# A change to a kernel

A Trainium2 kernel in Tile. Each change is traced through the code before it is run; then its result is given, and at the end why.

## The inputs

From the reference program:

~~~python
D_MODEL = 1024
BATCH = 1
SEQ = 512
DEPTH = 1
DEC_BATCH = 8
DEC_SEQ = 4
PAST_LEN = 4096
PAGE_SIZE = 128
MIX_WIDTH = D_MODEL
RET_WIDTH = MIX_WIDTH // 2
CONV_WIDTH = MIX_WIDTH - RET_WIDTH
RET_HEADS = 4
RET_DK = RET_WIDTH // RET_HEADS
RET_DV = RET_WIDTH // RET_HEADS
RET_CHUNK = 128
ROPE_BASE = 10000.0
CONV_K = 31
IN_WIDTH = 4 * RET_WIDTH + 2 * CONV_WIDTH
PEER_HEADS = 8
N_KEYS = 128
N_EXPERTS = N_KEYS * N_KEYS
PEER_DQ = 256
PEER_TOPK = 16
PEER_BLOCK = 128
ALPHA = (2.0 * DEPTH) ** 0.25
BETA = (8.0 * DEPTH) ** -0.25
LN_EPS = 1e-5
kernel_name = "hymba_retnet_conformer_peer_step"
_drawn_inputs = setup_inputs
def setup_inputs(seed: int = 0) -> dict:
    key = jax.random.key(seed)
    ks = jax.random.split(key, 24)
    def nrm(k, shape, scale):
        return jax.random.normal(k, shape, jnp.float32) * scale
    s_in = D_MODEL ** -0.5
    w_in = jnp.concatenate([
        nrm(ks[0], (DEPTH, D_MODEL, RET_WIDTH), s_in),
        nrm(ks[1], (DEPTH, D_MODEL, RET_WIDTH), s_in),
        nrm(ks[2], (DEPTH, D_MODEL, RET_WIDTH), s_in * BETA),
        nrm(ks[3], (DEPTH, D_MODEL, RET_WIDTH), s_in),
        nrm(ks[4], (DEPTH, D_MODEL, CONV_WIDTH), s_in),
        nrm(ks[5], (DEPTH, D_MODEL, CONV_WIDTH), s_in),
    ], axis=-1)
    return {
        "x_prompt": nrm(ks[6], (BATCH, SEQ, D_MODEL), 1.0),
        "x_sample": nrm(ks[7], (DEC_BATCH, DEC_SEQ, D_MODEL), 1.0),
        "state_retention": nrm(ks[8], (DEPTH, DEC_BATCH, RET_HEADS, RET_DK, RET_DV), 0.3),
        "cache_conv": nrm(ks[9], (DEPTH, DEC_BATCH, CONV_K - 1, CONV_WIDTH), 0.5),
        "w_in": w_in,
        "b_in": nrm(ks[10], (DEPTH, IN_WIDTH), 0.02),
        "dw_kernel": nrm(ks[11], (DEPTH, CONV_K, CONV_WIDTH), CONV_K ** -0.5),
        "dw_bias": nrm(ks[12], (DEPTH, CONV_WIDTH), 0.02),
        "conv_ln_g": 1.0 + nrm(ks[13], (DEPTH, CONV_WIDTH), 0.02),
        "conv_ln_b": nrm(ks[14], (DEPTH, CONV_WIDTH), 0.02),
        "w_out": nrm(ks[15], (DEPTH, MIX_WIDTH, D_MODEL), MIX_WIDTH ** -0.5 * BETA),
        "ln1_g": 1.0 + nrm(ks[16], (DEPTH, D_MODEL), 0.02),
        "ln1_b": nrm(ks[17], (DEPTH, D_MODEL), 0.02),
        "w_query": nrm(ks[18], (DEPTH, D_MODEL, PEER_HEADS * PEER_DQ), s_in),
        "sub_keys_1": nrm(ks[19], (DEPTH, PEER_HEADS, N_KEYS, PEER_DQ // 2), (PEER_DQ // 2) ** -0.5),
        "sub_keys_2": nrm(ks[20], (DEPTH, PEER_HEADS, N_KEYS, PEER_DQ // 2), (PEER_DQ // 2) ** -0.5),
        "peer_u": nrm(ks[21], (DEPTH, N_EXPERTS, D_MODEL), s_in),
        "peer_v": nrm(ks[22], (DEPTH, N_EXPERTS, D_MODEL), BETA * PEER_HEADS ** -0.5),
        "ln2_g": 1.0 + nrm(ks[23], (DEPTH, D_MODEL), 0.02),
        "ln2_b": nrm(jax.random.fold_in(key, 99), (DEPTH, D_MODEL), 0.02),
    }
def setup_inputs(seed=0):
    import zlib
    import numpy as np
    out = dict(_drawn_inputs(seed))
    spreads = {}
    factors = {'dw_bias': 4.716,
     'conv_ln_g': 18.189,
     'conv_ln_b': 35.664,
     'ln2_g': 23.428,
     'ln2_b': 23.394}
    for name, (base, spread) in spreads.items():
        noise = np.random.default_rng([zlib.crc32(name.encode()), seed]).standard_normal(out[name].shape)
        drawn = base * np.exp(spread * noise) if base else spread * noise
        out[name] = __import__('jax').numpy.asarray(drawn.astype(out[name].dtype))
    for name, factor in factors.items():
        out[name] = (out[name] * factor).astype(out[name].dtype)
    return out
~~~

## The kernel

This version passes the check below. Parts that the changes do not touch are left out, as marked.

~~~python
from contextlib import ExitStack
import numpy as np
import concourse.bass as bass
import concourse.tile as tile
from concourse import mybir
from concourse._compat import with_exitstack
F32 = mybir.dt.float32
F32R = mybir.dt.float32r
BF = mybir.dt.bfloat16
I32 = mybir.dt.int32
U32 = mybir.dt.uint32
I16 = mybir.dt.int16
AF = mybir.ActivationFunctionType
OP = mybir.AluOpType
AX = mybir.AxisListType
PSUM = bass.MemoryType.PSUM
D = 1024
NP, NS = 512, 32
NT = NP + NS
SB, SQ = 8, 4
H, DH, C = 4, 128, 128
CW, CK = 512, 31
PH, NK, TK = 8, 128, 16
PAST = 4096
ALPHA = 2.0 ** 0.25
EPS = 1e-5
NR = NT - 128
NG2 = NS + 128
ND = NR - NG2
TB = 8
KX = 60
UV = 4
FREE = 20
EG = (32, 20, 44, 32)
E0S = (0, 32, 52, 96)
ROWS = [(a, TK // (a + 1)) for a in range(TK)]
NCAND = sum(n for _, n in ROWS)
def _consts():
    f = np.float32
    parts = {}
    pos = np.concatenate([np.arange(128), PAST + np.tile(np.arange(SQ), SB), np.arange(128, NP)]).astype(f)
    inv = (f(10000.0) ** (-np.arange(0, DH, 2, dtype=f) / f(DH))).astype(f)
    ang = (pos[None, :] * inv[:, None]).astype(f)
    cos, sin = np.cos(ang).astype(f), np.sin(ang).astype(f)
    parts["cos"] = np.concatenate([cos, cos], 0)
    parts["sin"] = np.concatenate([-sin, sin], 0)
    lg = np.log(1.0 - 2.0 ** (-5.0 - np.arange(H)))
    i = np.arange(C)
    mp = (i[:, None] <= i[None, :])[:, None, :] * (DH ** -0.5) * np.exp(-(i + 1.0)[:, None] * lg)[:, :, None]
    parts["mask_p"] = mp.reshape(128, -1)
    s = np.arange(NS)
    si, sb = s % SQ, s // SQ
    ms = ((sb[:, None] == sb[None, :]) & (si[:, None] <= si[None, :]))[:, None, :] * (DH ** -0.5)
    ms = ms * np.exp(-(si + 1.0)[:, None] * lg)[:, :, None]
    z = np.zeros((128, H * NS))
    z[:NS] = ms.reshape(NS, -1)
    parts["mask_s"] = z
    parts["kc_p"] = (DH ** -0.5) * np.exp((C - 1.0 - i)[:, None] * lg)
    parts["gq_p"] = np.exp((i + 1.0)[:, None] * lg)
    parts["gq2_p"] = np.exp(2 * (i + 1.0)[:, None] * lg)
    for n, v in (("kc_s", (DH ** -0.5) * np.exp((SQ - 1.0 - si)[:, None] * lg)),
                 ("gq_s", np.exp((si + 1.0)[:, None] * lg)), ("gq2_s", np.exp(2 * (si + 1.0)[:, None] * lg)),
                 ("blk", (sb[:, None] == np.arange(SB)[None, :]) * 1.0)):
        z = np.zeros((128, v.shape[1]))
        z[:NS] = v
        parts[n] = z
    parts["ident"] = np.eye(128)
    parts["perm"] = np.eye(128)[(np.arange(128) + 64) % 128]
    parts["onesm"] = np.full((128, 128), 1.0 / CW)
    late = ("ident",)
    off, arr = {}, []
    for part in (0, 1):
        names = [n for n in parts if (n in late) == bool(part)]
        cols = 0
        for n in names:
            off[n] = (part, cols, parts[n].shape[1])
            cols += parts[n].shape[1]
        arr.append(np.concatenate([parts[n].astype(f) for n in names], 1))
    return arr, off
(CONST, CONST2), COFF = _consts()
GAMMA = [1.0 - 2.0 ** (-5.0 - h) for h in range(H)]
@with_exitstack
def tile_step(ctx: ExitStack, tc: tile.TileContext, a, o):
    nc = tc.nc
    V, S, T, G = nc.vector, nc.scalar, nc.tensor, nc.gpsimd
    per = ctx.enter_context(tc.tile_pool(name="per", bufs=1))
    gp = ctx.enter_context(tc.tile_pool(name="gp", bufs=3))
    gw = ctx.enter_context(tc.tile_pool(name="gw", bufs=3))
    wps, right = ExitStack(), ExitStack()
    wp = wps.enter_context(tc.tile_pool(name="wp", bufs=4, side="right", reuse_waits="tile"))
    sel = [right.enter_context(tc.tile_pool(name="sel", bufs=2, side="right"))]
    dr = ctx.enter_context(tc.tile_pool(name="dr", bufs=1, space=bass.MemoryType.DRAM))
    front = ExitStack()
    gx = front.enter_context(tc.tile_pool(name="gx", bufs=1, reuse_waits="tile"))
    fe = front.enter_context(tc.tile_pool(name="fe", bufs=1, reuse_waits="tile"))
    wk = front.enter_context(tc.tile_pool(name="wk", bufs=2, reuse_waits="tile"))
    ps = front.enter_context(tc.tile_pool(name="ps", bufs=5, space=PSUM, reuse_waits="tile"))
    ps0 = front.enter_context(tc.tile_pool(name="ps0", bufs=3, space=PSUM, reuse_waits="tile"))
    banks = [ps0]
    turn = [0]
    def mmps():
        turn[0] += 1
        return banks[turn[0] % len(banks)].tile([128, 512], F32, name="mm")
    xt_v = a["xT"]
    lead2 = gp.tile([128, 2048], F32, name="g")
    xT0 = lead2[:, 0:8 * 160].rearrange("p (k t) -> p k t", k=8)
    cst = [fe.tile([128, CONST.shape[1]], F32, name="cst"), per.tile([128, CONST2.shape[1]], F32, name="cst2")]
    def cc(n):
        part, c, w = COFF[n]
        return cst[part][:, c:c + w]
    cols = per.tile([128, 24 + 12 + 4 * CK], F32, name="cols")
    nc.scalar.dma_start(cols, a["cols"])
# ... lines 113 to 115 left out
    def load_w(view, c0, places=(), after=None):
        ws = []
        for q in range(2):
            w = wp.tile([128, 8, 256], F32, name="w") if not places or places[q] is None else places[q]
            load = nc.sync.dma_start(w, view[c0 // 256 + q])
            if after is not None:
                behind(load, after)
            ws.append(w)
        return ws
    def load_win(blk):
        return load_w(a["w_in"], blk * 512)
    blk = fe.tile([128, 8 * (NR - NS) + 8 * NR], F32, name="blk")
    kept = [blk[:, j * 2048:(j + 1) * 2048].rearrange("p (k e) -> p k e", k=8) for j in range(3)]
    W0 = {5: kept[0:2]}
    for k in (slice(0, 4), slice(4, 8)):
        nc.sync.dma_start(xT0[:, k], xt_v[:, k, 0:160])
        nc.sync.dma_start(kept[0][:, k], a["w_in"][10, :, k])
    nc.sync.dma_start(kept[1], a["w_in"][11])
    def bc_row(name, src, n, pool=per, q=nc.scalar, after=None):
        t = pool.tile([128, n], F32, name=name)
        load = q.dma_start(t, bass.AP(tensor=src.tensor, offset=src.offset, ap=[[0, 128], [1, n]]))
        if after is not None:
            behind(load, after)
        return t
    ident, perm, onesm = cc("ident"), cc("perm"), cc("onesm")
    def behind(ins, other):
        tc.add_manual_dep(ins.ins, other.ins.name, mybir.DependencyInfo(
            mybir.DependencyClass.NoSync, mybir.DependencyReason.DATA), reason="order")
    def small(name, shape, dt=F32, bufs=2):
        return wk.tile(shape, dt, name=name, bufs=bufs)
    iot = per.tile([128, NK, 2], BF, name="iot")
    G.iota(iot, pattern=[[1, NK], [0, 2]], base=0, channel_multiplier=0, allow_small_or_imprecise_dtypes=True)
    row = per.tile([128, NK], BF, name="row")
    G.iota(row, pattern=[[1, NK]], base=0, channel_multiplier=0, allow_small_or_imprecise_dtypes=True)
    mhalf = per.tile([128, 1], F32, name="mhalf")
    G.memset(mhalf, -0.5)
    eps_c = per.tile([128, 1], F32, name="eps_c")
    G.memset(eps_c, EPS)
    def rsqrt(dst, var):
        G.tensor_scalar(dst, var, EPS, None, op0=OP.add)
        G.tensor_tensor(dst, dst, mhalf[:dst.shape[0]].to_broadcast(list(dst.shape)), op=OP.pow)
    def pick(name, shape, dt=F32, bufs=2):
        return sel[0].tile(shape, dt, name=name, bufs=bufs)
    u_p = fe.tile([128, 4, CK - 1 + NP], F32, name="u_p")
    G.memset(u_p[:, :, 0:CK - 1], 0.0)
    u_s = fe.tile([128, 4, SB, CK - 1 + SQ], F32, name="u_s")
    Rst = fe.tile([128, H, DH], F32, name="Rst")
    def project(w, m, xT, c0, n):
        p = mmps()
        for k in range(8):
            T.matmul(p[:, :n], w[m // 2][:, k, (m % 2) * 128:(m % 2 + 1) * 128], xT[:, k, c0:c0 + n],
                     start=(k == 0), stop=(k == 7))
        return p[:, :n]
    def rope(w, blk, xT, n, col0, outs):
        def turn_head(h):
            pm = mmps()
            for c0, c1, dst in outs:
                A = dst[:, h]
                T.matmul(pm[:, c0:c1], perm, A, start=True, stop=True)
                B = small("ropeB", [128, 416], bufs=1)[:, :c1 - c0]
                V.tensor_mul(B, pm[:, c0:c1], cc("sin")[:, col0 + c0:col0 + c1])
                V.tensor_mul(A, A, cc("cos")[:, col0 + c0:col0 + c1])
                V.tensor_add(A, A, B)
# ... lines 179 to 186 left out
        turn_head(last)
        return ins
    def glu(wcg, wca, xT, n, p0, s0=None):
        for m in range(4):
# ... lines 191 to 195 left out
            L = n if s0 is None else s0
            V.scalar_tensor_tensor(u_p[:, m, CK - 1 + p0:CK - 1 + p0 + L], p[:, 0:L], bca, sg[:, 0:L],
                                   op0=OP.add, op1=OP.mult)
            if s0 is not None:
                c = slice(s0, s0 + NS)
                V.scalar_tensor_tensor(u_s[:, m, :, CK - 1:], p[:, c].rearrange("p (b i) -> p b i", b=SB), bca,
                                       sg[:, c].rearrange("p (b i) -> p b i", b=SB), op0=OP.add, op1=OP.mult)
    def silu_gate(w, xT, n, outs, table):
        for m in range(4):
            p = project(w, m, xT, 0, n)
            b = b_col[:, 12 + m:13 + m]
            if table:
                for c0, c1, dst in outs:
                    S.activation(dst[:, m], p[:, c0:c1], AF.Silu, bias=b)
                continue
            sg = small("sg", [128, 416], bufs=1)
            S.activation(sg[:, :n], p, AF.Sigmoid, bias=b)
            for c0, c1, dst in outs:
                V.scalar_tensor_tensor(dst[:, m], p[:, c0:c1], b, sg[:, c0:c1], op0=OP.add, op1=OP.mult)
# ... lines 215 to 228 left out
    def conv_s(y):
        yp = y.rearrange("p m (b i) -> p m b i", b=SB)
        for k in range(CK):
            w = dw[:, :, k].unsqueeze(2).unsqueeze(3).to_broadcast([128, 4, SB, SQ])
            if k == 0:
                V.tensor_tensor(yp, u_s[:, :, :, 0:SQ], w, op=OP.mult)
                V.tensor_tensor(y, y, dwb.unsqueeze(2).to_broadcast([128, 4, NS]), op=OP.add)
                continue
            t = small("tap_s", [128, 4, SB, SQ], bufs=1)
            V.tensor_tensor(t, u_s[:, :, :, k:k + SQ], w, op=OP.mult)
            V.tensor_add(yp, yp, t)
    def conv_norm(y, n):
# ... lines 241 to 252 left out
        for m in range(4):
            last = V.tensor_mul(y[:, m, :n], y[:, m, :n], rs[:, :n])
            S.activation(y[:, m, :n], y[:, m, :n], AF.Silu, bias=cg_b[:, m:m + 1], scale=cg_g[:, m:m + 1])
        return last
    bv, steps = [None], {}
    def project_v(w, xT, c0, n, v=None, after=None):
        p = mmps()
        for q in range(2):
            for k in range(8):
                mm = T.matmul(p[:n, q * 256:(q + 1) * 256], xT[:, k, c0:c0 + n], w[q][:, k, :], start=(k == 0),
                              stop=(k == 7))
                if after is not None:
                    behind(mm, after)
        if v is None:
            v = fe.tile([128, 512], F32, name="v", bufs=4)
        V.tensor_add(v[:n], p[:n], bv[0][:n])
        return v
    def head_norm(po, n, kind):
        st = small("hst", [128, H, 6])
# ... lines 272 to 279 left out
        nb = small("hnb", [128, H])
        steps[kind] = V.scalar_tensor_tensor(nb[:n], mv[:n, :, 0], -1.0, rs[:n], op0=OP.mult, op1=OP.mult)
        on = small("on", [128, 512])
        for h in range(H):
            S.activation(on[:n, h * DH:(h + 1) * DH], po[:n, h * DH:(h + 1) * DH], AF.Identity,
                         bias=nb[:n, h:h + 1], scale=rs[:n, h:h + 1])
        return on
    def gate_heads(on, n, gT, c0):
        pt = mmps().rearrange("p (h t) -> p h t", h=H)
        for h in range(H):
            T.transpose(pt[:, h, :n], on[:n, h * DH:(h + 1) * DH], ident[:n, :n])
        V.tensor_mul(gT[:, :, c0:c0 + n], gT[:, :, c0:c0 + n], pt[:, :, :n])
    def k_tokens(kT, c0, n, kind):
        pt = mmps()
        kt = small("ktok", [128, 512], bufs=1)
        for h in range(H):
            T.transpose(pt[:n, h * DH:(h + 1) * DH], kT[:, h, c0:c0 + n], ident)
        for h in range(H):
            S.activation(kt[:n, h * DH:(h + 1) * DH], pt[:n, h * DH:(h + 1) * DH], AF.Copy,
                         scale=cc("kc_" + kind)[:n, h:h + 1])
        return kt
    def scores(qT, kT, c0):
        pa = mmps()
        for h in range(H):
            T.matmul(pa[:, h * 128:(h + 1) * 128], kT[:, h, c0:c0 + C], qT[:, h, c0:c0 + C], start=True, stop=True)
        sc = small("sc", [128, 512])
        V.tensor_mul(sc, pa, cc("mask_p"))
        return sc
    def attend(chunk, sc, qT, v, c0):
        po = mmps()
        for h in range(H):
            hs = slice(h * DH, (h + 1) * DH)
            T.matmul(po[:, hs], sc[:, h * 128:(h + 1) * 128], v[:, hs], start=True, stop=(chunk == 0))
            if chunk:
                T.matmul(po[:, hs], qT[:, h, c0:c0 + C], Rst[:, h], start=False, stop=True)
        return po
    def advance(chunk, kt, v):
        pk = mmps()
        for h in range(H):
            hs = slice(h * DH, (h + 1) * DH)
            T.matmul(pk[:, hs], kt[:, hs], v[:, hs], start=True, stop=True)
        if chunk == 0:
            S.activation(Rst.rearrange("p h d -> p (h d)"), pk, AF.Copy)
        else:
            for h in range(H):
                V.scalar_tensor_tensor(Rst[:, h], Rst[:, h], float(GAMMA[h] ** C), pk[:, h * DH:(h + 1) * DH],
# ... lines 326 to 328 left out
    def retain_s(qT, kT, v, gT, after):
        n = NS
        pa = mmps()
        for h in range(H):
            behind(T.matmul(pa[:n, h * n:(h + 1) * n], kT[:, h, 0:n], qT[:, h, 0:n], start=True, stop=True), after)
        sc = small("sc", [128, 512])
        V.tensor_mul(sc[:n, :H * n], pa[:n, :H * n], cc("mask_s")[:n])
        kt = k_tokens(kT, 0, n, "s")
        po = mmps()
        for h in range(H):
            T.matmul(po[:, h * n:(h + 1) * n], v[:n, h * DH:(h + 1) * DH], sc[:n, h * n:(h + 1) * n],
                     start=(h == 0), stop=False, skip_group_check=True)
        room = keys_or_scratch()
        for b in range(0, SB, 2):
# ... lines 343 to 352 left out
            for h in range(H):
                pk = mmps()[:, 0:256]
                for j in range(2):
                    T.matmul(pk[:, j * DH:(j + 1) * DH], kt[:n, h * DH:(h + 1) * DH], vx[j][:n, h * DH:(h + 1) * DH],
                             start=True, stop=True)
                V.scalar_tensor_tensor(r0[:, :, h], r0[:, :, h], float(GAMMA[h] ** SQ),
                                       pk.rearrange("p (b e) -> p b e", b=2), op0=OP.mult, op1=OP.add)
            nc.sync.dma_start(o[4][0, b:b + 2].rearrange("b h d e -> d b h e"), r0)
        oT = small("oT", [128, 128], bufs=1)
        S.activation(oT[:, :H * n], po[:, :H * n], AF.Copy)
        pt = mmps()
        for h in range(H):
            T.transpose(pt[:n, h * DH:(h + 1) * DH], oT[:, h * n:(h + 1) * n], ident)
        on = head_norm(pt, n, "s")
        gate_heads(on, n, gT, 0)
    def caches():
        p = mmps()
        for m in range(4):
            T.transpose(p[:CK - 1, m * 128:(m + 1) * 128], u_p[:, m, NP:NP + CK - 1], ident)
        t = small("on", [128, 512])
        S.activation(t[:CK - 1], p[:CK - 1], AF.Copy)
        nc.sync.dma_start(o[3][0, 0], t[:CK - 1])
        un = small("oT", [128, 128], bufs=1)
        V.tensor_copy(un[:, :4 * NS].rearrange("p (m b i) -> p m b i", m=4, b=SB), u_s[:, :, :, CK - 1:])
        p = mmps()
        for m in range(4):
            T.transpose(p[:NS, m * 128:(m + 1) * 128], un[:, m * NS:(m + 1) * NS], ident)
        t = small("on", [128, 512])
        S.activation(t[:NS], p[:NS], AF.Copy)
        for b in range(SB):
            nc.sync.dma_start(o[5][0, b, CK - 1 - SQ:], t[b * SQ:(b + 1) * SQ])
        behind(nc.sync.dma_start(o[5][0, :, 0:CK - 1 - SQ], a["cache_conv"][0, :, SQ:]), lastk)
    def layer_norm(t, n, g, b, src=None, table=False):
        st = gw.tile([128, 2, 6], F32, name="lst", bufs=3)
        mv = gw.tile([128, 2], F32, name="lmv", bufs=3)
        halves = [slice(q * 512, (q + 1) * 512) for q in range(2)]
        for q, c in enumerate(halves):
            V.bn_stats(st[:n, q], src[q][:n] if src else t[:n, c])
        V.bn_aggr(mv[:n], st[:n])
        rs = gw.tile([128, 1], F32, name="lrs", bufs=3)
        if table:
            S.activation(rs[:n], mv[:n, 1:2], AF.Sqrt, bias=eps_c[:n])
        else:
            rsqrt(rs[:n], mv[:n, 1:2])
        cs = halves if src else [slice(0, D)]
        for q, c in enumerate(cs):
            V.scalar_tensor_tensor(t[:n, c], src[q][:n] if src else t[:n, c], mv[:n, 0:1], g[:n, c],
                                   op0=OP.subtract, op1=OP.mult)
        if table:
            V.reciprocal(rs[:n], rs[:n])
        for c in cs:
            steps["ln"] = V.scalar_tensor_tensor(t[:n, c], t[:n, c], rs[:n], b[:n, c], op0=OP.mult, op1=OP.add)
    bv[0] = bc_row("b_v", a["b_in"][:, 1024:1536], 512, fe)
    def residual(bank, xT, blocks, c0):
        for j, k in enumerate(blocks):
            T.matmul(bank[:, j * 128:(j + 1) * 128], xT[:, k, c0:c0 + 128], scaled, start=(j == 0), stop=False,
                     skip_group_check=True)
    def mix_mm(n, gT, y, c0, wo, xT=None):
        banks_ = [mmps(), mmps()]
# ... lines 412 to 414 left out
        for src, k0 in ((y, 4), (gT, 0)):
            for q in range(2):
                for s in range(2):
                    for k in range(4):
                        last = T.matmul(banks_[q][:n, s * 256:(s + 1) * 256], src[:, k, c0:c0 + n],
                                        wo[q * 2 + s][:, k0 + k, :], start=(xT is None and k0 == 4 and s == 0 and k == 0),
                                        stop=(k0 == 0 and s == 1 and k == 3), skip_group_check=True)
        return banks_, last
    def mix_norm(x1, n, x1T, c0, src=None):
        layer_norm(x1, n, ln1[0], ln1[1], src)
        for q in range(2):
            pt = mmps().rearrange("p (k t) -> p k t", k=4)
            for k in range(4):
                last = T.transpose(pt[:, k, :n], x1[:n, (q * 4 + k) * 128:(q * 4 + k + 1) * 128], ident[:n, :n])
            S.activation(x1T[:, q * 4:q * 4 + 4, c0:c0 + n], pt[:, :, :n], AF.Copy)
        return last
    def keys_or_scratch():
        return sel[0].tile([128, 2 * D], F32, name="keys", bufs=1)
    keys = []
    def load_keys(q=nc.scalar, after=None):
        keys[:] = [keys_or_scratch().rearrange("p (h s k) -> p h s k", h=PH, s=2)]
        load = q.dma_start(keys[0], a["keysT"])
        if after is not None:
            behind(load, after)
    def top16(dst, idx, s, w):
        first = V.max(dst[:, 0:8], s)
        V.max_index(idx[:, 0:8], dst[:, 0:8], s)
        V.match_replace(s, dst[:, 0:8], s, -3.0e38)
        V.max(dst[:, 8:16], s)
        V.max_index(idx[:, 8:16], dst[:, 8:16], s)
        return first
    def retrieve(q_of, hs, w, r, E, gate, e0, later=None):
        n, nh = w * r, len(hs)
        vf = pick("vf", [128, 2, nh, 2, TK])
        vv, fi = vf[:, 0], vf[:, 1]
        iu = pick("iu", [128, nh, 2, TK], U32)
        for j, hh in enumerate(hs):
            p = mmps()
            for b in range(r):
                for s in range(2):
                    T.matmul(p[b * w:(b + 1) * w, s * NK:(s + 1) * NK], q_of(hh * r + b, s), keys[0][:, hh * r + b, s],
                             start=True, stop=True)
            sb = pick("score", [128, 2, NK])
            S.activation(sb[:n].rearrange("p s k -> p (s k)"), p[:n, :2 * NK], AF.Copy)
            for s in range(2):
                first = top16(vv[:n, j, s], iu[:n, j, s], sb[:n, s], NK)
                if later:
                    later(first)
        V.tensor_copy(fi[:n], iu[:n])
        V.tensor_scalar(fi[:n, :, 1], fi[:n, :, 1], float(NK), None, op0=OP.mult)
        cand = pick("cand", [128, 2, nh, NCAND], bufs=1)
        both, src = cand.rearrange("p q h c -> p (q h) c"), vf.rearrange("p q h s k -> p (q h) s k")
        off = 0
# ... lines 468 to 497 left out
    gx2, fence, held = [], [], {}
    def hold(k, ins):
        held[k] = ins
    def gather(x1, idx, gate, acc, slots):
        for k in slots:
            spare = gx if x1 is x1_0 and k < KX else (gx2[0] if gx2 and len(slots) == 128 else None)
            t = (spare if spare is not None and k % 4 == 3 else gp).tile([128, 2 * D], F32, name="g")
            G.indirect_dma_start(out=t, out_offset=None, in_=a["uv"],
                                 in_offset=bass.IndirectOffsetOnAxis(ap=idx[:, k:k + 1], axis=0))
            act = gw.tile([128, 2], F32, name="act")
            dot = V.scalar_tensor_tensor(t[:, :D], t[:, :D], 1.0, x1, op0=OP.mult, op1=OP.mult, accum_out=act[:, 0:1])
            if x1 is x1_0:
                for k0, ins in held.items():
                    if k >= k0:
                        behind(dot, ins)
            if fence and (len(slots) == 128 or k >= FREE):
                behind(dot, fence[0])
            wgt = gw.tile([128, 1], F32, name="wgt")
            S.activation(act[:, 1:2], act[:, 0:1], AF.Gelu)
            S.activation(wgt, act[:, 1:2], AF.Copy, scale=gate[:, k:k + 1])
            v = t[:, D:]
            if k == slots[0]:
                S.activation(acc, v, AF.Copy, scale=wgt)
            else:
                V.scalar_tensor_tensor(acc, v, wgt, acc, op0=OP.mult, op1=OP.add)
            yield
    def finish(x1, f, n, dsts, t, table=False):
        for q in range(2):
            c = slice(q * 512, (q + 1) * 512)
            V.scalar_tensor_tensor(t[:n, c], x1[:n, c], ALPHA, f[q][:n], op0=OP.mult, op1=OP.add)
        layer_norm(t, n, ln2[0], ln2[1], table=table)
        for p0, p1, dst in dsts:
            nc.sync.dma_start(dst, t[p0:p1])
    def run(*gens):
        live = list(gens)
        while live:
            for g in list(live):
                for _ in range(g[1]):
                    if next(g[0], "end") == "end":
                        live.remove(g)
                        break
    x1_0 = per.tile([128, D], F32, name="x1_0")
    x1_dram = dr.tile([NG2, D], F32, name="x1_dram")
    E0 = per.tile([128, PH, TK], F32, name="E0")
    GT0 = per.tile([128, PH, TK], F32, name="GT0")
    I0 = per.tile([128, PH * TK], I32, name="I0")
    acc0 = per.tile([128, D], F32, name="acc")
    GSP = {"s": (32, 4), "b": (128, 1)}
    Eg, GTg, Ig = {}, {}, {}
    for g, (w_, r_) in GSP.items():
        Eg[g] = per.tile([128, PH // r_, TK], F32, name=f"E{g}")
        GTg[g] = per.tile([128, PH // r_, TK], F32, name=f"GT{g}")
        Ig[g] = per.tile([128, PH // r_ * TK], I32, name=f"I{g}")
    e1T = per.tile([128, ND], F32, name="e1T")
    e2T = per.tile([128, ND], BF, name="e2T")
    gtT = per.tile([128, 3, ND], BF, name="gtT")
    n = NR
    lead = gp.tile([128, 4, 4, 128], F32, name="g")
    y0, q0, k0, g0 = (lead[:, q] for q in range(4))
    qT, kT, gT, y = (blk[:, c0:c0 + 4 * w].rearrange("p (h t) -> p h t", h=4) for c0, w in (
        (0, n - NS), (4 * (n - NS), n - NS), (8 * (n - NS), n), (8 * (n - NS) + 4 * n, n)))
    s_ = slice(0, NS)
    samples = fe.tile([128, 4, 4, NS], F32, name="samples")
    yS, qS, kS, gS = (samples[:, q] for q in range(4))
# ... lines 562 to 565 left out
    W0[2] = load_w(a["w_in"], 2 * 512, [t.rearrange("p (k e) -> p k e", k=8) for t in (
        gx.tile([128, 2 * D], F32, name="g"), per.tile([128, 8 * n], F32, name="x1T")[:, 0:2 * D])])
# ... lines 568 to 579 left out
    on = head_norm(po, C, "p")
    silu_gate(load_win(3), xT0, 160, both(g0, gS), True)
    gate_heads(on, C, g0, 0)
    ln1 = [bc_row("lng", a["ln1_g"], D, q=nc.gpsimd, after=lastq), bc_row("lnb", a["ln1_b"], D, q=nc.gpsimd, after=lastq)]
    load_keys(nc.gpsimd, lastk)
    wo = load_w(a["w_out"], 0) + load_w(a["w_out"], 512, [kept[2], None], lastq)
    x1T0 = gp.tile([128, 8, 128], F32, name="g")
    xr = fe.tile([128, D], F32, name="xr0")
    behind(nc.gpsimd.dma_start(xr, a["x"][0:128]), lastq)
    pm, last = mix_mm(128, g0, y0, 0, wo)
    vs = [project_v(W0[2], xT0, 128, NS, after=last)]
    for q in range(2):
        c = slice(q * 512, (q + 1) * 512)
        V.scalar_tensor_tensor(x1_0[:, c], xr[:, c], ALPHA, pm[q], op0=OP.mult, op1=OP.add)
    scaled = per.tile([128, 128], F32, name="scaled")
# ... lines 595 to 598 left out
    xT = per.tile([128, 8, n], F32, name="x1T")
# ... lines 600 to 603 left out
    for h0 in range(0, PH, 2):
        w = load_w(a["w_query"], h0 * 256)
        qq = small("qe", [128, 4, 128], bufs=1)
        for hs in ([h0], [h0 + 1]) if h0 == 0 else ([h0, h0 + 1],):
            for h in hs:
                for s in range(2):
                    m = (h - h0) * 2 + s
                    S.activation(qq[:, m], project(w, m, x1T0, 0, 128), AF.Copy)
            retrieve(lambda h, s: qq[:, (h - h0) * 2 + s], hs, 128, 1, E0, GT0, hs[0], led and (lambda ins: behind(ins, led[0])))
            ss = slice(hs[0] * TK, (hs[-1] + 1) * TK)
            c = V.tensor_copy(I0[:, ss], E0.rearrange("p h k -> p (h k)")[:, ss])
            led = led or [c]
    conv_s(yS)
    retain_s(qS, kS, vs[0], gS, last0)
    banks[:] = [ps]
    r = slice(NS, n)
    wcg, wca = W0[5], load_win(4)
    glu(wcg, wca, xT, n - NS, 128)
# ... lines 622 to 629 left out
    def retain(c):
        c0 = C * (c - 1)
        sc = scores(qT, kT, c0)
        kt = k_tokens(kT, c0, C, "p")
        po = attend(c, sc, qT, vs[c], c0)
        advance(c, kt, vs[c])
        ons[c] = head_norm(po, C, "p")
    retain(1)
    retain(2)
    hold(48, steps["p"])
    banks[:] = [ps]
    silu_gate(wg, xT, n - NS, [(0, n - NS, gT[:, :, r])], False)
    wo = load_w(a["w_out"], 0) + load_w(a["w_out"], 512)
    S.activation(y[:, :, s_], yS, AF.Copy)
    hold(50, conv_norm(y, n))
    S.activation(gT[:, :, s_], gS, AF.Copy)
    banks[:] = [ps, ps, ps0, ps, ps0, ps, ps, ps0]
    xrs, pms, room = {}, {}, keys_or_scratch()
    def mix_a(c0, m, place):
        xrs[c0] = fe.tile([128, D], F32, name="xr0") if place is None else room[:, place * D:(place + 1) * D]
        if c0:
            pms[c0], _ = mix_mm(m, gT, y, c0, wo, x1T)
            return
        x1, pms[c0] = xrs[c0], None
        nc.scalar.dma_start(x1[:m], a["x"][128:128 + m])
        pm, _ = mix_mm(m, gT, y, c0, wo)
        for q in range(2):
            c = slice(q * 512, (q + 1) * 512)
            V.scalar_tensor_tensor(x1[:m, c], x1[:m, c], ALPHA, pm[q][:m], op0=OP.mult, op1=OP.add)
    def mix_b(c0, m):
        mix_norm(xrs[c0], m, x1T, c0, pms[c0])
        if c0 < NG2:
            nc.sync.dma_start(x1_dram[c0:c0 + m], xrs[c0][:m])
    gate_heads(ons[1], C, gT, NS)
    gate_heads(ons[2], C, gT, NS + C)
    retain(3)
    hold(52, steps["p"])
    gate_heads(ons[3], C, gT, NS + 2 * C)
    mix_a(0, NS, None)
    mix_a(NS, C, 0)
    mix_b(0, NS)
    hold(56, steps["ln"])
    mix_a(NS + C, C, 1)
    mix_b(NS, C)
    hold(60, steps["ln"])
    mix_a(NS + 2 * C, C, None)
    mix_b(NS + C, C)
    hold(64, steps["ln"])
    mix_b(NS + 2 * C, C)
    hold(68, steps["ln"])
    caches()
    gather0 = gather(x1_0, I0, g0_gates, acc0, range(PH * TK))
    for _ in range(KX):
        next(gather0)
    front.close()
    right.close()
    uvp = ctx.enter_context(tc.tile_pool(name="uvp", bufs=UV, reuse_waits="tile"))
    gap = ctx.enter_context(tc.tile_pool(name="gap", bufs=1, reuse_waits="tile"))
    pdn = ctx.enter_context(tc.tile_pool(name="pdn", bufs=2, space=PSUM, reuse_waits="tile"))
    left = ExitStack()
    rp = left.enter_context(tc.tile_pool(name="rp", bufs=1, reuse_waits="tile"))
    sel[0] = left.enter_context(tc.tile_pool(name="sel", bufs=2))
    leftp = ExitStack()
    pq = leftp.enter_context(tc.tile_pool(name="pq", bufs=4, space=PSUM, reuse_waits="tile"))
    banks[:] = [pq]
    load_keys()
    ln2 = [bc_row("lng", a["ln2_g"], D), bc_row("lnb", a["ln2_b"], D)]
    GW = {2: gap.tile([128, EG[2], ND], F32, name="Ga")}
    def place(e):
        g = max(i for i in range(4) if E0S[i] <= e)
        return GW[g][:, e - E0S[g]]
    def place2(e):
        g = max(i for i in range(4) if E0S[i] <= e)
        return GW[g][:, e - E0S[g]:e - E0S[g] + 2]
    def scores_of(e, ne=1):
        sp = pdn.tile([128, 2, ND], F32, name="sp")
        for i in range(ne):
            u = uvp.tile([128, D], F32, name="uv").rearrange("p (k e) -> p k e", k=8)
            nc.sync.dma_start(u, a["ut"][e + i])
            for k in range(8):
                T.matmul(sp[:, i], u[:, k], x1T[:, k, NG2:], start=(k == 0), stop=(k == 7), skip_group_check=True)
        return sp[:, 0:ne] if ne > 1 else sp[:, 0]
    qs = rp.tile([128, 16, n], F32, name="qs")
    eg = rp.tile([128, 4, PH, TK], F32, name="eg")
    def topk_of(g, c0, which):
        w_, r_ = GSP[g]
        for h0 in which:
            retrieve(lambda h, s: qs[:, h * 2 + s, c0:c0 + w_], [h0] if r_ > 1 else [h0, h0 + 1], w_, r_, Eg[g], GTg[g], h0)
            ss = slice(h0 * TK, (h0 + (1 if r_ > 1 else 2)) * TK)
            V.tensor_copy(Ig[g][:, ss], Eg[g].rearrange("p h k -> p (h k)")[:, ss])
    for h0 in range(0, PH, 2):
# ... lines 721 to 727 left out
    for g in range(2):
        ef = eg[:, g].rearrange("p h k -> p (h k)")
        ei = rp.tile([128, 128], I32, name="ei")
        V.tensor_copy(ei, ef)
        V.tensor_scalar(ei, ei, NK - 1, None, op0=OP.bitwise_and)
        e1 = rp.tile([128, 128], F32, name="e1")
        V.tensor_copy(e1, ei)
        e2 = rp.tile([128, 128], F32, name="e2")
        V.tensor_sub(e2, ef, e1)
        V.tensor_scalar(e2, e2, 1.0 / NK, None, op0=OP.mult)
        p = mmps().rearrange("p (q t) -> p q t", q=4)
        for q, t in enumerate((e1, e2, eg[:, 2 + g].rearrange("p h k -> p (h k)"))):
            T.transpose(p[:, q], t, ident)
        gr = rp.tile([128, 128], F32, name="e2")
        S.activation(gr, p[:, 2], AF.Copy)
        cs = slice(g * 128, (g + 1) * 128)
        S.activation(e1T[:, cs], p[:, 0], AF.Copy, scale=-1.0)
        S.activation(e2T[:, cs], p[:, 1], AF.Copy)
# ... lines 746 to 750 left out
    topk_of("s", 0, range(2))
    for e in range(E0S[2], E0S[3], 2):
        S.activation(place2(e), scores_of(e, 2), AF.Gelu)
    gbs = ExitStack()
    gb = gbs.enter_context(tc.tile_pool(name="gb", bufs=1, side="right", reuse_waits="tile"))
    GW[0] = gb.tile([128, EG[0], ND], F32, name="Gb")
    for e in range(0, EG[0], 2):
        S.activation(place2(e), scores_of(e, 2), AF.Gelu)
    for _ in gather0:
        pass
    left.close()
    leftp.close()
    dn = ctx.enter_context(tc.tile_pool(name="dn", bufs=1, reuse_waits="tile"))
    dw_ = ctx.enter_context(tc.tile_pool(name="dw_", bufs=4, reuse_waits="tile"))
    gc = ctx.enter_context(tc.tile_pool(name="gc", bufs=1, reuse_waits="tile"))
    pacc = ctx.enter_context(tc.tile_pool(name="pacc", bufs=1, space=PSUM, reuse_waits="tile"))
    pB = [[pacc.tile([128, 512], F32, name=f"pB{b}{q}") for q in range(2)] for b in range(2)]
    for b in range(2):
        for q in range(2):
            residual(pB[b][q], x1T, range(q * 4, q * 4 + 4), NG2 + b * 128)
    GW[1] = gc.tile([128, EG[1], ND], F32, name="Gc")
    def pairs_of(x, t1):
        return x[:, t1:t1 + TB].rearrange("p (a b) -> p a b", b=2).unsqueeze(2)
    def build(bt, e0, ne, nt):
        pt = None
        for t1 in range(0, ND, TB):
            off = bt.tile([128, TB, NK], BF, name="off", bufs=1)
            for t in range(TB):
                S.activation(off[:, t], row, AF.Abs, bias=e1T[:, t1 + t:t1 + t + 1])
            A = bt.tile([128, TB, NK], BF, name="A")
            S.activation(A, off, AF.Relu, bias=1.0, scale=-1.0)
            M = bt.tile([128, TB // 2, ne, 2], BF, name="M")
            V.tensor_tensor(M, iot[:, e0:e0 + ne].unsqueeze(1).to_broadcast([128, TB // 2, ne, 2]),
                            pairs_of(e2T, t1).to_broadcast([128, TB // 2, ne, 2]), op=OP.is_equal)
            B = bt.tile([128, 3, TB // 2, ne, 2], BF, name="B")
            for q in range(3):
                V.tensor_tensor(B[:, q], M, pairs_of(gtT[:, q], t1).to_broadcast([128, TB // 2, ne, 2]), op=OP.mult)
            for t in range(t1, t1 + TB):
                if t % nt == 0:
                    pt = pdn.tile([128, nt, ne], F32, name="mm")
                for q in range(3):
                    T.matmul(pt[:, t % nt], A[:, t - t1], B[:, q, (t - t1) // 2, :, t % 2], start=(q == 0), stop=(q == 2))
                if t % nt == nt - 1:
                    yield pt, slice(t - nt + 1, t + 1)
    def s_stage(e, n=ND):
        sp, G_ = scores_of(e), place(e)
        W = dw_.tile([128, ND], F32, name="W")
        S.activation(W[:, :n], sp[:, :n], AF.Gelu)
        if n < ND:
            S.activation(G_[:, n:], sp[:, n:], AF.Gelu)
        V.tensor_mul(G_[:, :n], G_[:, :n], W[:, :n])
    ahead = []
    def v_row(e):
        vt = uvp.tile([128, D], F32, name="uv")
        nc.sync.dma_start(vt, a["uv"][e * NK:(e + 1) * NK, D:])
        return vt
    def v_products(e, vt, b):
        W = place(e)
        for q in range(2):
            T.matmul(pB[b][q], W[:, b * 128:(b + 1) * 128], vt[:, q * 512:(q + 1) * 512],
                     start=False, stop=(e == NK - 1), skip_group_check=True)
    def first_keys():
        with tc.tile_pool(name="bt", bufs=2, reuse_waits="tile") as bt:
            done = 0
            for pt, ts in build(bt, 0, E0S[3], 4):
                for g, e0, e1, ready in ((0, 0, EG[0], True), (2, 0, EG[2], True), (1, 0, done, True), (1, done, EG[1], False)):
                    if e0 == e1:
                        continue
                    to = GW[g][:, e0:e1, ts]
                    part = pt[:, :, E0S[g] + e0:E0S[g] + e1].rearrange("p t e -> p e t")
                    if ready:
                        last = V.tensor_mul(to, to, part)
                    else:
                        V.tensor_copy(to, part)
                if ts.stop % 12 == 0 and done < EG[1]:
                    s_stage(E0S[1] + done, ts.stop)
                    done += 1
                elif done == EG[1] and len(ahead) < UV:
                    ahead.append(v_row(len(ahead)))
                    v_products(len(ahead) - 1, ahead[-1], 0)
        return last
    def last_keys():
        with tc.tile_pool(name="bt", bufs=2, reuse_waits="tile") as bt:
            for pt, ts in build(bt, E0S[3], EG[3], 16):
                S.activation(GW[3][:, :, ts], pt.rearrange("p t e -> p e t"), AF.Copy)
                yield
    def v_stage(e):
        vt = v_row(e)
        for b in range(2):
            v_products(e, vt, b)
    def phases():
        for e, vt in enumerate(ahead):
            v_products(e, vt, 1)
            yield
        for e in range(len(ahead), EG[0]):
            v_stage(e)
            yield
        gbs.close()
        gd = ctx.enter_context(tc.tile_pool(name="gd", bufs=1, side="right", reuse_waits="tile"))
        GW[3] = gd.tile([128, EG[3], ND], F32, name="Gd")
        b = last_keys()
        more = iter(range(E0S[3], NK))
        for e in range(E0S[1], E0S[3]):
            v_stage(e)
            if next(b, "end") == "end":
                for _ in range(1):
                    k = next(more, None)
                    if k is not None:
                        s_stage(k)
            yield
        for e in range(E0S[3], NK - UV):
            v_stage(e)
            yield
        ends = [(e, v_row(e)) for e in range(NK - UV, NK)]
        for b in range(2):
            for e, vt in ends:
                v_products(e, vt, b)
                yield
    def fetched():
        t = dn.tile([128, D], F32, name="yt")
        finish(x1_0, [acc0[:, 0:512], acc0[:, 512:]], 128, [(0, 128, o[0][0, 0:128])], t)
        yield
        for g, c0, dst in (("s", 0, o[1].rearrange("b i d -> (b i) d")), ("b", NS, o[0][0, 128:256])):
            w_, r_ = GSP[g]
            x1g = dn.tile([128, D], F32, name="x1g")
            for b in range(r_):
                nc.scalar.dma_start(x1g[b * w_:(b + 1) * w_], x1_dram[c0:c0 + w_])
            ac = per.tile([128, D], F32, name="acc")
            yield from gather(x1g, Ig[g], GTg[g].rearrange("p h k -> p (h k)"), ac, range(128 // r_))
            t = dn.tile([128, D], F32, name="yt")
            for b in range(1, r_):
                part = dn.tile([128, D], F32, name="yt")
                S.activation(part[:w_], ac[b * w_:(b + 1) * w_], AF.Copy)
                V.tensor_add(ac[:w_], ac[:w_], part[:w_])
            finish(x1g, [ac[:, 0:512], ac[:, 512:]], w_, [(0, w_, dst)], t, g == "b")
            yield
    fence.append(first_keys())
    gx2.append(ctx.enter_context(tc.tile_pool(name="gx2", bufs=1, reuse_waits="tile")))
    run((phases(), 1), (fetched(), 2))
    for b in range(2):
        t = gp.tile([128, 2 * D], F32, name="g")[:, :D]
        layer_norm(t, 128, ln2[0], ln2[1], pB[b], True)
        for q in range(2):
            c = slice(q * 512, (q + 1) * 512)
            nc.sync.dma_start(o[0][0, 256 + b * 128:384 + b * 128, c], t[:, c])
_OUTS = [((1, 512, 1024), 'float32'), ((8, 4, 1024), 'float32'), ((1, 1, 4, 128, 128), 'float32'),
         ((1, 1, 30, 512), 'float32'), ((1, 8, 4, 128, 128), 'float32'), ((1, 8, 30, 512), 'float32')]
def layouts(inputs):
# ... lines 899 to 906 left out
    arr = {
# ... lines 908 to 911 left out
        "cache_conv": i["cache_conv"], "cacheT": i["cache_conv"][0].transpose(2, 0, 1),
        "ut": i["peer_u"][0].reshape(NK, NK, 8, 128).transpose(1, 3, 2, 0),
        "uv": np.concatenate([i["peer_u"][0], i["peer_v"][0]], 1).reshape(NK, NK, 2 * D).transpose(1, 0, 2).reshape(NK * NK, -1),
    }
    return {k: np.ascontiguousarray(v) for k, v in arr.items()}
def kernel(**inputs):
    import concourse.bacc as _bacc
    from concourse.bass_utils import run_bass_kernel_spmd as _run
    nc = _bacc.Bacc("TRN2", target_bir_lowering=False, num_devices=1)
    arrays, args = {}, {}
    for name, v in layouts(inputs).items():
        arrays[f"in_{name}_dram"] = v
        args[name] = nc.dram_tensor(f"in_{name}_dram", v.shape, mybir.dt.from_np(v.dtype), kind="ExternalInput").ap()
    outs = []
    for n, (shape, dtype) in enumerate(_OUTS):
        dt = mybir.dt.from_np(np.dtype(dtype))
        outs.append(nc.dram_tensor(f"out_{n}_dram", shape, dt, kind="ExternalOutput").ap())
    with tile.TileContext(nc, schedule_with_timeline_sim=True) as tc:
        tile_step(tc, args, outs)
    r = _run(nc, [arrays], core_ids=[0])
    return tuple(r.results[0][f"out_{n}_dram"] for n in range(len(_OUTS)))
~~~

## The check

Each version is built for the chip and then run in the instruction-level simulator with its race detector on. The run must end, and the outputs must be finite and agree with the reference within bounds. A version can fail by a data race, a semaphore race, a deadlock, NaN or inf, wrong values, a read of memory that it has not written, or a refusal by the build. The simulator fills memory that was never written with NaN and refuses most reads of bytes that still belong to an earlier tile. Tile gives a tile its slot at its first write; tiles of one tag take their slots in the order in which the code first writes them, while other ready work may be reordered; a deadlock over slots is found when the kernel is built. The race detector takes semaphore waits and drains, with what follows from them, as order. Queue order serves between TensorE's matmuls and transposes, except in the row-tile case below; on another engine it does not order a compute instruction's write after an earlier compute instruction's read, whatever the distance. It also counts as data races, when nothing orders them, two engines on one PSUM bank and 32-partition quadrant, reads included; two matmuls from different row tiles of one tiling mode into one bank and quadrant; and two Pool instructions in which different Q7 cores both read or both write the same 16 partitions, the cores being counted from each operand's start partition. A wait on an engine's compute instruction covers its earlier compute instructions. Most reads of SBUF or PSUM bytes last written under another tensor's name are refused, padding included.

## Change 1, to the kernel above

~~~diff
--- before.py
+++ after.py
@@ -28,8 +28,9 @@
 NG2 = NS + 128
 ND = NR - NG2
 TB = 8
-KX = 60
+KX = 48
 UV = 4
+AHEAD = 8
 FREE = 20
 EG = (32, 20, 44, 32)
 E0S = (0, 32, 52, 96)
@@ -668,15 +669,15 @@
     mix_a(0, NS, None)
     mix_a(NS, C, 0)
     mix_b(0, NS)
-    hold(56, steps["ln"])
+    hold(54, steps["ln"])
     mix_a(NS + C, C, 1)
     mix_b(NS, C)
-    hold(60, steps["ln"])
+    hold(57, steps["ln"])
     mix_a(NS + 2 * C, C, None)
     mix_b(NS + C, C)
-    hold(64, steps["ln"])
+    hold(60, steps["ln"])
     mix_b(NS + 2 * C, C)
-    hold(68, steps["ln"])
+    hold(62, steps["ln"])
     caches()
     gather0 = gather(x1_0, I0, g0_gates, acc0, range(PH * TK))
     for _ in range(KX):
@@ -789,9 +790,10 @@
                 if t % nt == 0:
                     pt = pdn.tile([128, nt, ne], F32, name="mm")
                 for q in range(3):
-                    T.matmul(pt[:, t % nt], A[:, t - t1], B[:, q, (t - t1) // 2, :, t % 2], start=(q == 0), stop=(q == 2))
+                    mm = T.matmul(pt[:, t % nt], A[:, t - t1], B[:, q, (t - t1) // 2, :, t % 2], start=(q == 0),
+                                  stop=(q == 2))
                 if t % nt == nt - 1:
-                    yield pt, slice(t - nt + 1, t + 1)
+                    yield pt, slice(t - nt + 1, t + 1), mm
     def s_stage(e, n=ND):
         sp, G_ = scores_of(e), place(e)
         W = dw_.tile([128, ND], F32, name="W")
@@ -799,20 +801,21 @@
         if n < ND:
             S.activation(G_[:, n:], sp[:, n:], AF.Gelu)
         V.tensor_mul(G_[:, :n], G_[:, :n], W[:, :n])
-    ahead = []
+    ahead, marks = [], []
     def v_row(e):
         vt = uvp.tile([128, D], F32, name="uv")
         nc.sync.dma_start(vt, a["uv"][e * NK:(e + 1) * NK, D:])
         return vt
     def v_products(e, vt, b):
-        W = place(e)
+        W, ps_ = place(e), []
         for q in range(2):
-            T.matmul(pB[b][q], W[:, b * 128:(b + 1) * 128], vt[:, q * 512:(q + 1) * 512],
-                     start=False, stop=(e == NK - 1), skip_group_check=True)
+            ps_.append(T.matmul(pB[b][q], W[:, b * 128:(b + 1) * 128], vt[:, q * 512:(q + 1) * 512],
+                                start=False, stop=(e == NK - 1), skip_group_check=True))
+        return ps_
     def first_keys():
         with tc.tile_pool(name="bt", bufs=2, reuse_waits="tile") as bt:
             done = 0
-            for pt, ts in build(bt, 0, E0S[3], 4):
+            for pt, ts, mm in build(bt, 0, E0S[3], 4):
                 for g, e0, e1, ready in ((0, 0, EG[0], True), (2, 0, EG[2], True), (1, 0, done, True), (1, done, EG[1], False)):
                     if e0 == e1:
                         continue
@@ -825,13 +828,16 @@
                 if ts.stop % 12 == 0 and done < EG[1]:
                     s_stage(E0S[1] + done, ts.stop)
                     done += 1
-                elif done == EG[1] and len(ahead) < UV:
-                    ahead.append(v_row(len(ahead)))
-                    v_products(len(ahead) - 1, ahead[-1], 0)
+                if ts.stop >= 192 and ts.stop % 8 == 0:
+                    marks.append(mm)
+            for mm in marks[:AHEAD]:
+                ahead.append(v_row(len(ahead)))
+                for p in v_products(len(ahead) - 1, ahead[-1], 0):
+                    behind(p, mm)
         return last
     def last_keys():
         with tc.tile_pool(name="bt", bufs=2, reuse_waits="tile") as bt:
-            for pt, ts in build(bt, E0S[3], EG[3], 16):
+            for pt, ts, _ in build(bt, E0S[3], EG[3], 16):
                 S.activation(GW[3][:, :, ts], pt.rearrange("p t e -> p e t"), AF.Copy)
                 yield
     def v_stage(e):
@@ -839,8 +845,8 @@
         for b in range(2):
             v_products(e, vt, b)
     def phases():
-        for e, vt in enumerate(ahead):
-            v_products(e, vt, 1)
+        for e in [*range(AHEAD - UV, AHEAD), *range(AHEAD - UV)]:
+            v_products(e, ahead[e] if e >= AHEAD - UV else v_row(e), 1)
             yield
         for e in range(len(ahead), EG[0]):
             v_stage(e)
~~~

### Trace

1. The hunks, in order.
 - `KX = 48` (was 60), new `AHEAD = 8`. `KX` sets which slots of `gather` may use pool `gx` and how many `next(gather0)` run before `front.close()`.
 - Hold keys 56, 60, 64, 68 become 54, 57, 60, 62. These give NoSync edges from Vector dots to earlier Vector instructions.
 - `build` keeps the last matmul as `mm` and yields three values.
 - `marks` list added; `v_products` returns its two matmuls (PSUM `pB[b][q]`, SBUF `place(e)`, which is `GW[0]` for the rows in `ahead`, tag `uv`).
 - `first_keys` drops the in-loop rows and adds, after the loop, eight rows with `b = 0` and edges to `marks`.
 - `last_keys` unpacks three values.
 - `phases` does `b = 1` for rows 4..7 from kept tiles, then rows 0..3 from reloaded ones.

2. `KX`. The spare rule is `spare = gx if x1 is x1_0 and k < KX`, used when `k % 4 == 3`. With 48, `gx` serves k = 3, 7, ..., 47, which is 12 tiles in one slot. The loop `for _ in range(KX): next(gather0)` emits k = 0..47; the generator stops at its `yield` after k = 47. `front.close()` follows. Does k = 48 or later touch the closed pool? `k < KX` is false, and `gx2` is empty until after `first_keys()`, while `for _ in gather0: pass` precedes that. So k = 48..127 all use `gp`, which stays open to the end.

3. Is the remainder of `gather0` still consumed? 80 slots remain instead of 68, and the drain loop takes whatever is left. Lines 721 to 727 and 746 to 750 are left out and may advance it too; a larger remainder cannot exhaust earlier. Outside `gather0` itself, `acc0` is read only in `fetched()`, which runs after the drain.

4. Holds. All seven calls `hold(48..62, ...)` are made before the body of `gather0` starts, so `held` is complete: 48, 50, 52, 54, 57, 60, 62, with distinct keys. Dots k = 0..47 meet none. k = 48 gets the edge to `steps["p"]` of `retain(2)`; k = 55 gets those for 48, 50, 52, 54; k = 62 and above get all. Every target is earlier in the code, and both ends are on Vector.

5. Can the holds form a cycle through the Pool queue? `layer_norm` uses `rsqrt`, which runs on `G`, and the gathers are issued on `G` too. Gather k waits for a slot freed only after an older dot; that dot follows an `ln` instruction; that one needs `rsqrt` on the same queue. The suspect order would put a gather ahead of the `rsqrt`. A gather can take a slot only after the release that follows the older dot, and that dot carries the edge to the `ln` instruction, which depends on its `rsqrt`. So the chain puts the `rsqrt` before such a gather. All edges point from earlier code to later code, so no cycle arises. The tighter keys add constraints of the same direction only.

6. Front space. Tiles of `uvp`, `gap` and the others may lie over `gx`, `fe`, `wk`. Their first writes wait for releases by instructions emitted before `front.close()`. The gathers that use `gx` now end at k = 47, and no dot below 48 is held, so these releases depend on fewer instructions than with 60. No new buffer is added; sizes and bufs are unchanged, so no space sum is needed.

7. `build`. `ND = 416 - 160 = 256`. With `nt = 4`, yields come at `ts.stop` 4, 8, ..., 256; `mm` is the q = 2 matmul of t = `ts.stop - 1`, always set before the yield. With `nt = 16` the same holds. Both visible consumers unpack three values.

8. Marks. The condition `ts.stop >= 192 and ts.stop % 8 == 0` gives 192, 200, ..., 256, nine entries; `marks[:8]` takes 192..248. Thus `ahead` has length 8, equal to `AHEAD`, and `range(len(ahead), EG[0])` is 8..31. Meanwhile `done` reaches 20 at `ts.stop` 240, so all of group 1 is still staged.

9. Slots of tag `uv` (4). The last `s_stage` at 240 loads its `u` tile; then rows 0..3 are written, and row 4 needs a slot freed. Does row 0 stay alive? In `phases`, `ahead[e]` is used only when `e >= AHEAD - UV`, that is 4..7. Row 0's last reader is therefore its `b = 0` pair, which waits for its DMA, its `W` and the mark at 192, all earlier. Rows 4..7 take the four slots in turn. They remain held until `phases` runs their `b = 1` products first. Then `v_row(0)` takes the slot released by row 4, and so on to row 3, then `v_stage(8)`. No row waits on a later one, so the suspicion of a slot deadlock closes.

10. Do products read finished weights? `W = place(e)` for e = 0..7 is in `GW[0]`; `b = 0` reads columns 0..127. These are multiplied at `ts` up to 128 by `V.tensor_mul(to, to, part)`. The matmuls now come after the whole loop in the code, so Tile records the read after the writes whatever granularity it tracks. The mark edge is only an added lower bound on the same engine. For `b = 1`, columns 128..255 need `ts` up to 256; those writes also precede in the code.

11. Counts into PSUM. Rows 0..7 with `b = 0`: once each. Rows 0..7 with `b = 1`: list `[4,5,6,7,0,1,2,3]`, once each. Rows 8..31 both through `v_stage`. The sums start from `residual`, whose first matmul has `start=True` and comes earlier; all products have `start=False`, and `stop` still falls at e = 127. Addition order changes only rounding. The Trainium skill's PSUM page says a matmul without `first_mm` adds where the bit is set; the `residual` matmuls wrote all 512 columns, so all bits are set.

12. Bank conflicts. Banks: `pdn` has `sp` and `mm` at two each, `pacc` four; total 8. Products touch only `pacc` banks, which no other engine reads until the final `layer_norm`. Operands are full 128-row, so no row tiles differ. `vt` is F32 in SBUF as before; the reload reads DRAM input that is never written.

13. `gbs.close()` still follows all products of rows 0..31, and `GW[3]` reuses that space after the reads. `last` returned for the fence is still a Vector multiply inside the loop. The new `for mm` shadows nothing used later.

14. Weighing: the riskiest new access is row 4's load over row 0's slot while `b = 1` of row 0 is still owed. It is closed by `ahead[e] if e >= AHEAD - UV else v_row(e)`, which reloads row 0. The hold and pool changes point only backwards in the code. The forecast is that the version passes, with the small remaining doubt in scheduling over slots and the left-out lines.

Verdict before the run: it passes the check (chance of passing: 88 in 100).

### Result

The version passed the check. It also gave the right result on a Trainium2 chip.

## Why change 1 passed

A near version deadlocked:

~~~text
DeadlockException: Deadlock detected!
Tile uv_7971 (needed by I-7972, InstDMACopy from kernel.py::807) is waiting for a slot of tag 'uv' (without tag= or offset=, a tile's tag is its name) of pool 'uvp' (bufs=4); all of that tag's slots are held by uv_7951, uv_7955, uv_7959, uv_7963.
Tile mm_9056 (needed by I-9057, InstMatmult from kernel.py::793) is waiting for a slot of tag 'mm' (without tag= or offset=, a tile's tag is its name) of pool 'pdn' (bufs=2); all of that tag's slots are held by mm_8836, mm_8946.
[cut]
~~~

From that version to this one:

~~~diff
--- before.py
+++ after.py
@@ -846,6 +846,6 @@
             v_products(e, vt, b)
     def phases():
-        for e, vt in enumerate(ahead):
-            v_products(e, vt if e >= AHEAD - UV else v_row(e), 1)
+        for e in [*range(AHEAD - UV, AHEAD), *range(AHEAD - UV)]:
+            v_products(e, ahead[e] if e >= AHEAD - UV else v_row(e), 1)
             yield
         for e in range(len(ahead), EG[0]):
~~~

The easiest place to break was the second pass over the eight `ahead` rows with four `uv` slots. When `phases` starts, rows 4 to 7 hold every slot and still owe their `b = 1` products, while rows 0 to 3 need a slot each to be reloaded.

The line that keeps it right is `for e in [*range(AHEAD - UV, AHEAD), *range(AHEAD - UV)]:`. Rows 4, 5, 6, 7 are used first in the code and free their slots in turn, and `v_row(0)`, which comes after them in the code, can write once row 4's slot is released.

The near version differs only there: `for e, vt in enumerate(ahead):` reaches row 0 first. Its message shows `uv_7971` waiting with all four slots held, for a load at line 807, which is the one in `v_row`: row 0's reload against rows 4 to 7. The held rows' next products into `pB[1][q]` come after row 0's product in the code. Those add into the same PSUM tile, which likely keeps Tile from moving them ahead, so no slot is released. The waiting `mm_9056` is likely a result further along.

The deciding rule is that a tile holds its slot until its last accessor, so the last accessors of the tiles that hold all of a tag's slots must not all wait on a later tile of that tag. It comes from the code's order together with the message. Nothing in the near version reached a chip.

The trace in hindsight. Step 9 decided it: rows 4 to 7 "remain held until `phases` runs their `b = 1` products first", then `v_row(0)` takes row 4's slot. The near version's deadlock confirms that this order matters.

Step 14 weighs the opposite wait, row 4's load over row 0's slot, and `ahead[e] if e >= AHEAD - UV else v_row(e)` does close that one. The near version has the same condition and reload and still deadlocked, on row 0's reload against rows 4 to 7; step 14 leaves that wait out, and the order of the list closes it.

The counts hold on recount: 12 `gx` tiles, 80 remaining slots, seven holds, nine marks, `done` at 20 by 240, eight banks.

Step 3 rests partly on left-out lines. The result settles the doubts over the holds, the pool closing and the slots.

To carry over. When rows are kept in a full tag and others are reloaded into the same tag, check that the kept rows' last reads come before the first reload in the code, above all where the products add into one PSUM tile.
